# A change to a kernel

A Trainium2 kernel in raw Bass. Each change is traced through the code before it is run; then its result is given, and at the end why.

## The inputs

From the reference program:

~~~python
D_MODEL = 1024
BATCH = 1
SEQ = 512
DEPTH = 1
GRID_W = 64
CTX_LEN = 256
N_MOD = 6
NORM_EPS = 1e-6
FOURIER_GROUPS = 4
FOURIER_GROUP_DIM = 64
FOURIER_WIDTH = FOURIER_GROUPS * FOURIER_GROUP_DIM
DIFF_HEADS = 6
DIFF_HEAD_DIM = 64
DIFF_VALUE_DIM = 2 * DIFF_HEAD_DIM
DIFF_QK_WIDTH = DIFF_HEADS * 2 * DIFF_HEAD_DIM
DIFF_V_WIDTH = DIFF_HEADS * DIFF_VALUE_DIM
IN_WIDTH = FOURIER_WIDTH + 2 * DIFF_QK_WIDTH + DIFF_V_WIDTH
MIX_WIDTH = FOURIER_WIDTH + DIFF_V_WIDTH
QUERY_BLOCK = 128
ROPE_BASE = 10000.0
ROPE_AXIS_DIM = DIFF_HEAD_DIM // 2
N_EXPERTS = 64
TOP_K = 8
N_EXPERT_GROUPS = 8
TOP_K_GROUPS = 4
D_EXPERT = 256
ROUTED_SCALE = 2.5
EXPERT_BLOCK = 128
kernel_name = "hybrid_fourier_diffattn_moe_dit"
_drawn_inputs = setup_inputs
def setup_inputs(seed: int = 0) -> dict:
    key = jax.random.key(seed)
    ks = jax.random.split(key, 26)
    def nrm(k, shape, scale):
        return jax.random.normal(k, shape, jnp.float32) * scale
    def gain(k, shape):
        return 1.0 + 0.1 * jax.random.normal(k, shape, jnp.float32)
    d = D_MODEL
    return {
        "x": nrm(ks[0], (BATCH, SEQ, d), 1.0),
        "c": nrm(ks[1], (BATCH, d), 1.0),
        "ctx": nrm(ks[2], (BATCH, CTX_LEN, d), 1.0),
        "c_ctx": nrm(ks[3], (d,), 1.0),
        "w_mod": nrm(ks[4], (DEPTH, d, N_MOD * d), d ** -0.5),
        "b_mod": nrm(ks[5], (DEPTH, N_MOD * d), 0.02),
        "g_attn_pre": gain(ks[6], (DEPTH, d)),
        "g_attn_post": gain(ks[7], (DEPTH, d)),
        "w_in": nrm(ks[8], (DEPTH, d, IN_WIDTH), d ** -0.5),
        "w_fourier": nrm(ks[9], (DEPTH, FOURIER_GROUPS, FOURIER_GROUP_DIM, FOURIER_GROUP_DIM), FOURIER_GROUP_DIM ** -0.5),
        "lambda_q1": nrm(ks[10], (DEPTH, DIFF_HEAD_DIM), 0.1),
        "lambda_k1": nrm(ks[11], (DEPTH, DIFF_HEAD_DIM), 0.1),
        "lambda_q2": nrm(ks[12], (DEPTH, DIFF_HEAD_DIM), 0.1),
        "lambda_k2": nrm(ks[13], (DEPTH, DIFF_HEAD_DIM), 0.1),
        "g_subln": gain(ks[14], (DEPTH, DIFF_VALUE_DIM)),
        "w_out": nrm(ks[15], (DEPTH, MIX_WIDTH, d), MIX_WIDTH ** -0.5),
        "g_ffn_pre": gain(ks[16], (DEPTH, d)),
        "g_ffn_post": gain(ks[17], (DEPTH, d)),
        "w_router": nrm(ks[18], (DEPTH, d, N_EXPERTS), d ** -0.5),
        "router_bias": nrm(ks[19], (DEPTH, N_EXPERTS), 0.01),
        "w_gate": nrm(ks[20], (DEPTH, N_EXPERTS, d, D_EXPERT), d ** -0.5),
        "w_up": nrm(ks[21], (DEPTH, N_EXPERTS, d, D_EXPERT), d ** -0.5),
        "w_down": nrm(ks[22], (DEPTH, N_EXPERTS, D_EXPERT, d), D_EXPERT ** -0.5),
        "ws_gate": nrm(ks[23], (DEPTH, d, D_EXPERT), d ** -0.5),
        "ws_up": nrm(ks[24], (DEPTH, d, D_EXPERT), d ** -0.5),
        "ws_down": nrm(ks[25], (DEPTH, D_EXPERT, d), D_EXPERT ** -0.5),
    }
def setup_inputs(seed=0):
    import zlib
    import numpy as np
    out = dict(_drawn_inputs(seed))
    spreads = {}
    factors = {}
    for name, (base, spread) in spreads.items():
        noise = np.random.default_rng([zlib.crc32(name.encode()), seed]).standard_normal(out[name].shape)
        drawn = base * np.exp(spread * noise) if base else spread * noise
        out[name] = jnp.asarray(drawn.astype(out[name].dtype))
    for name, factor in factors.items():
        out[name] = (out[name] * factor).astype(out[name].dtype)
    return out
~~~

## The kernel

This version passes the check below. Parts that the changes do not touch are left out, as marked.

~~~python
import math
from contextlib import ExitStack
import concourse.bass as bass
from concourse import mybir
F32 = mybir.dt.float32
I32 = mybir.dt.int32
U32 = mybir.dt.uint32
ALU = mybir.AluOpType
ACT = mybir.ActivationFunctionType
AX = mybir.AxisListType.X
P = 128
D = 1024
KC = D // P
NLAT, NCTX = 512, 256
NT = NLAT // P
# ... lines 16 to 18 left out
HEADS, HD = 6, 64
VD = 2 * HD
QKW = HEADS * VD
NE, TOPK, NGRP, TOPG = 64, 8, 8, 4
# ... lines 23 to 28 left out
UNITS = HEADS * NT
U = 4
MAXOV = NLAT * TOPK // P - 1
TURNS = NE // U + MAXOV
SPAN, SPANS = 6, 8
assert SPAN * SPANS >= TURNS - 1
NB = (TURNS + 1) * U
SKIP = 100000.0
GU_W = KC * DE
WBUF = 3 * GU_W
# ... lines 39 to 41 left out
C_ID, C_TRI, C_IOTA, C_LT, C_V, C_CC, C_SC = 0, 128, 256, 448, 512, 544, 672
C_MAP = 800
C_ROW = 802
C_ALL = 803
def at(index, size):
    return slice(index, index + size) if isinstance(index, int) else bass.ds(index, size)
# ... lines 48 to 50 left out
def build(nc, A):
    ctx = ExitStack()
    sb = lambda name, shape, dt=F32: ctx.enter_context(nc.sbuf_tensor(name, shape, dt))
    sem = lambda name: ctx.enter_context(nc.semaphore(name))
    with ctx:
# ... lines 56 to 60 left out
        freg = sb("freg", [P, 2560])
        grow = sb("grow", [P, 2, D])
        const = sb("const", [P, C_ALL])
# ... lines 64 to 67 left out
        gain = sb("gain", [P, 4, KC])
        modc = sb("modc", [P, 6, KC, 2])
        scl1 = sb("scl1", [P, KC, 2])
        rowc = sb("rowc", [P, 4, KC])
# ... lines 72 to 77 left out
        take = sb("take", [P, U], I32)
        put = sb("put", [P, U, 4], I32)
        ps = ctx.enter_context(nc.psum_tensor("ps", [P, 8, 512], F32))
# ... lines 81 to 89 left out
        qreg = heap[:, 0:2 * WBUF]
# ... lines 91 to 98 left out
        gsum, rank, idxf, skf, wkf, pf, bf = (rt[:, 1792 + 32 * i:1824 + 32 * i] for i in range(7))
        slots = rt[:, 0:5 * NB].bitcast(I32).rearrange("p (b k) -> p b k", k=5)
        steer = rt[0:1, 1408:1408 + NB + 3].bitcast(I32)
        table = rt[:, 1024:1024 + 2 * NB]
# ... lines 103 to 126 left out
        iota = const[:, C_IOTA:C_IOTA + NB]
# ... lines 128 to 131 left out
        dve_step, pool_step = sem("dve_step"), sem("pool_step")
# ... lines 133 to 136 left out
        mod_done, mod_ready = sem("mod_done"), sem("mod_ready")
# ... lines 138 to 149 left out
        pv_done, o_copied, o_square, o_rms, o_normed = sem("pv_done"), sem("o_copied"), sem("o_square"), sem("o_rms"), sem("o_normed")
        ot_done, ot_out = sem("ot_done"), sem("ot_out")
        rowc_ready, row_done = sem("rowc_ready"), sem("row_done")
# ... lines 153 to 159 left out
        place_ready, places, table_copied, table_spread, xg_zero = (
            sem(n) for n in ("place_ready", "places", "table_copied", "table_spread", "xg_zero"))
        hot_ready, hot_used, slots_ready, steer_ready = sem("hot_ready"), sem("hot_used"), sem("slots_ready"), sem("steer_ready")
        sgu_done, s_gate, s_up, s_mid, smt_done, smt_out, sy_done, sy_out = (
            sem(n) for n in ("sgu_done", "s_gate", "s_up", "s_mid", "smt_done", "smt_out", "sy_done", "sy_out"))
        w_in = [sem(f"w_in{s}") for s in range(U)]
        take_ready, put_ready = sem("take_ready"), sem("put_ready")
# ... lines 167 to 190 left out
        def item_landed(eng, name):
            i = place[name]
            eng.wait_ge(item_in[i % NFRONT], 16 * (i // NFRONT + 1))
# ... lines 194 to 239 left out
        def proj_plan():
# ... lines 241 to 243 left out
            for i, (c, t) in enumerate(proj_units):
# ... lines 245 to 248 left out
                if rope:
# ... lines 250 to 276 left out
                    def pool_step_(e, c=c, width=width, slot=slot, n=n_rope):
# ... lines 278 to 280 left out
                        e.tensor_tensor(a, a, b, ALU.add).then_inc(rope_sum, 1)
# ... lines 282 to 326 left out
        def _(sp):
            col = lambda a: a.rearrange("(p c) -> p c", c=KC)
            sp.dma_start(colc[:, 0], col(A["c"][0])).then_inc(cond_in, 16)
            sp.dma_start(colc[:, 1], col(A["c_ctx"])).then_inc(cond_in, 16)
            sp.dma_start(const[:], A["consts"]).then_inc(const_in, 16)
            xl = A["x"][0].rearrange("(t p) n -> t p n", p=P)
            xc = A["ctx"][0].rearrange("(t p) n -> t p n", p=P)
            for t in range(NCT):
                sp.dma_start(xctx[:, t], xc[t]).then_inc(x_in[t], 16)
            for t in range(NT):
                sp.dma_start(xres[:, t], xl[t]).then_inc(x_in[NCT + t], 16)
            for i, (name, _, _) in enumerate(items):
                if i >= NFRONT:
                    _, used, count = items[i - NFRONT]
                    sp.wait_ge(used, count)
                for dst, src in source(name):
                    sp.dma_start(dst, src).then_inc(item_in[i % NFRONT], 16)
                if name == "shd":
                    break
            for t in range(NT):
                sp.wait_ge(h2_ready, t + 1)
                sp.dma_start(h2_dram[t * P:(t + 1) * P, :], h2[:, t % 2]).then_inc(h2_stored[t % 2], 16)
            def load_expert(s, e):
                v = gate_up(wbuf(s))
                sp.dma_start(v[:, 0], A["w_gate"][0, e].rearrange("(p c) n -> p c n", c=KC)).then_inc(w_in[s], 16)
                sp.dma_start(v[:, 1], A["w_up"][0, e].rearrange("(p c) n -> p c n", c=KC)).then_inc(w_in[s], 16)
# ... lines 353 to 363 stand in the diff
                with sp.If(q * SPAN + 1 < turns):
                    with sp.Fori(1, SPAN + 1) as i:
                        g = (q * SPAN + i).with_bounds(min_val=1, max_val=TURNS - 1)
                        with sp.If(g < turns):
                            for u in range(U):
                                code = [sp.value_load(steer[0:1, at(u * (NB // U) + g - i, 1)], min_val=0,
                                                      max_val=2 * (NE // U) - 1) for i in range(2)]
                                sp.wait_ge(dn_done, g * U + (u - U + 1))
                                with sp.If((code[0] >> 1) > (code[1] >> 1)):
                                    e = (code[0] >> 1).with_bounds(min_val=1, max_val=NE // U - 1) * U + u
                                    v = gate_up(wbuf(u))
                                    for k, name in enumerate(("w_gate", "w_up")):
                                        w = A[name][0].rearrange("e (p c) n -> p e (c n)", c=KC)
                                        sp.dma_start(v[:, k].rearrange("p c n -> p (c n)").unsqueeze(1),
                                                     w[:, bass.ds(e, 1)]).then_inc(w_in[u], 16)
                                    w = A["w_down"][0].rearrange("e (c p) n -> p e c n", c=2)
                                    sp.dma_start(down(wbuf(u)).unsqueeze(1), w[:, bass.ds(e, 1)]).then_inc(w_in[u], 16)
            sp.wait_ge(moe_done, 1)
            yv = y_dram.rearrange("(t p k) (h n) -> t h p k n", p=P, k=TOPK, h=2)
            for c in range(2 * NT):
                if c >= RBUFS:
                    sp.wait_ge(r_red, c - RBUFS + 1)
                sp.dma_start(ranks(c), yv[c // 2, c % 2]).then_inc(r_in[c], 16)
            for t in range(NT):
                for x in r_fin:
                    sp.wait_ge(x, t + 1)
                sp.dma_start(A["out"][0, t * P:(t + 1) * P, :], shy[:, t]).then_inc(stored, 16)
            sp.wait_ge(stored, 16 * NT)
            for s in h2_stored:
                sp.wait_ge(s, 16 * NT // 2)
        @block.scalar
        def _(act):
            col = lambda a: a.rearrange("(p c) -> p c", c=KC)
            small = [(bmod[:], A["b_mod"][0].rearrange("(m p c) -> p m c", m=6, c=KC)),
                     (gain[:, 0], col(A["g_attn_pre"][0])), (gain[:, 1], col(A["g_attn_post"][0])),
                     (gain[:, 2], col(A["g_ffn_pre"][0])), (gain[:, 3], col(A["g_ffn_post"][0])),
# ... lines 400 to 411 left out
            for t in range(NCT + NT):
                act.wait_ge(x_in[t], 16)
                src = xctx[:, t] if t < NCT else xres[:, t - NCT]
                act.activation(xn[:, t], src, ACT.Square, accum_out=nrm[:, 0, t:t + 1]).then_inc(squares, 1)
# ... lines 416 to 423 left out
            act.wait_ge(mod_ready, 3)
            for c in range(KC):
                act.wait_ge(hctx_raw, c + 1)
                act.activation(hT[:, c, 0:NCTX], hT[:, c, 0:NCTX], ACT.Identity,
                               bias=modc[:, 0, c, 1:2], scale=scl1[:, c, 1:2]).then_inc(hctx_ready, 1)
# ... lines 429 to 438 left out
            def exps(n, h, qt):
                need(act, at_done, n - 1)
                for m in range(2):
                    act.wait_ge(nmax[m], n + 1)
                    act.activation(prob[:, qt % 2, m], psf[:, 1024 * m:1024 * m + NTOK], ACT.Exp,
                                   bias=stat[:, qt, m:m + 1], accum_out=stat[:, qt, 2 + m:3 + m]).then_inc(exped[m], 1)
# ... lines 445 to 447 left out
            def square(n, qt):
                act.wait_ge(pv_done, n + 1)
                act.wait_ge(combined, n + 1)
                act.activation(osb[:, qt % 2], ps[:, 6, 0:VD], ACT.Copy, scale=stat[:, qt, 4:5]).then_inc(o_copied, 1)
                act.wait_ge(o_copied, n + 1)
                act.activation(junk, osb[:, qt % 2], ACT.Square, accum_out=stat[:, qt, 7:8]).then_inc(o_square, 1)
            def ot_evac(n, h, qt):
                act.wait_ge(ot_done, n + 1)
                act.activation(mixT[:, at((2 + h) * NLAT + qt * P, P)], ps[:, 7, 0:P], ACT.Copy,
                               scale=gsub[:, 1:2]).then_inc(ot_out, 1)
# ... lines 458 to 491 left out
            for t in range(NT):
# ... lines 493 to 498 left out
                act.activation(sq, xres[:, t], ACT.Square, accum_out=nrm[:, 0, 10 + t:11 + t]).then_inc(x1_square, 1)
# ... lines 500 to 577 left out
        def _(pe):
            mm = nc.tensor.matmul
            def modulation(m):
                item_landed(pe, f"mod{m}0")
                if m >= 2:
                    pe.wait_ge(mod_ready, m - 1 if m < 4 else m)
                w = [item(f"mod{m}{h}").rearrange("p (k n) -> p k n", k=4) for h in range(2)]
                for k in range(KC):
                    if k == 4:
                        item_landed(pe, f"mod{m}1")
                    for g in range(4):
                        last = mm(ps[32 * g:32 * g + 32, 6 + m % 2, 0:256], silc[:, k],
                                  w[k // 4][:, k % 4, 256 * g:256 * g + 256], start=(k == 0), stop=(k == KC - 1))
                last.then_inc(mod_done, 1)
# ... lines 592 to 625 left out
            for i, (c, t) in enumerate(proj_units):
# ... lines 627 to 630 left out
                for k in range(KC):
# ... lines 632 to 635 left out
                    last = mm(ps[:, i % 4], hT[:, k, t * P:(t + 1) * P], w[:, k], start=(k == 0), stop=(k == KC - 1))
                last.then_inc(proj_done, 1)
                if i == 0:
                    pe.wait_ge(wbd_in, 64)
                    for j in range(2):
                        for s in range(2):
                            last = mm(ps[:, 7, (2 * j + s) * P:(2 * j + s + 1) * P],
                                      const[:, (C_CC, C_SC)[s]:(C_CC, C_SC)[s] + P], wbd[:, j], start=True, stop=True)
# ... lines 644 to 648 left out
            pe.wait_ge(roped, sum(1 for s, _ in plan_proj["free"] if s is roped))
            pe.wait_ge(turn_out, n_turn)
            pe.wait_ge(bd_ready, 1)
            for t in range(NT):
                for j in range(2):
                    last = mm(ps[:, t, 256 * j:256 * j + 256], FT[:, j, t * P:(t + 1) * P],
                              bd[:, j].rearrange("p s n -> p (s n)"), start=True, stop=True)
                last.then_inc(g_done, 1)
            item_landed(pe, "dft")
            dft = item("dft").rearrange("p (s t n) -> p s t n", s=2, t=NT)
            pe.wait_ge(g_ready, NT)
            for j in range(2):
                for t in range(NT):
                    for s in range(2):
# ... lines 663 to 669 stand in the diff
                    pe.wait_ge(q_staged, n + 1)
                need(pe, exped[m], n)
                mm(ps[:, 2 * m], qz[:, qt % 2, m], kT[:, at(h * NTOK, 512)], start=True, stop=True)
                mm(ps[:, 2 * m + 1, 0:256], qz[:, qt % 2, m], kT[:, at(h * NTOK + 512, 256)],
                   start=True, stop=True).then_inc(s_done[m], 1)
            def values(n, h, qt):
                pe.wait_ge(at_out[0], n + 1)
                pe.wait_ge(at_out[1], n + 1)
                need(pe, o_copied, n)
                for k in range(NCT + NT):
                    last = mm(ps[:, 6, 0:VD], aT[:, qt % 2, k * P:(k + 1) * P], vt[:, k, at(h * VD, VD)],
# ... lines 681 to 690 left out
            def turn_out_rows(n, qt):
                pe.wait_ge(o_normed, n + 1)
                need(pe, ot_out, n)
                nc.tensor.transpose(ps[:, 7, 0:P], onrm[:, qt % 2], ident).then_inc(ot_done, 1)
            def pe_unit(h, u):
# ... lines 696 to 699 left out
                    turn_probs(n - 2, (u - 2) % 4)
                scores(n, h, u, 1)
                if not first or u >= 3:
                    values(n - 3, h - (1 if u < 3 else 0), (u - 3) % 4)
# ... lines 704 to 710 stand in the diff
                for u in range(NT):
                    pe_unit(h, u)
            turn_probs(UNITS - 2, 2)
            values(UNITS - 3, HEADS - 1, 1)
            turn_out_rows(UNITS - 4, 0)
            turn_probs(UNITS - 1, 3)
            values(UNITS - 2, HEADS - 1, 2)
            turn_out_rows(UNITS - 3, 1)
# ... lines 719 to 724 stand in the diff
                if i >= 2:
                    pe.wait_ge(row_out[half], i // 2)
                for c in range(4):
                    last = mm(ps[:, 4 + half, c * P:(c + 1) * P],
                              rowc[:, r, 4 * half + c:4 * half + c + 1].broadcast_to([P, P]), ident,
                              start=True, stop=True)
# ... lines 731 to 737 stand in the diff
                if t:
                    pe.wait_ge(h2t_act, t)
                    pe.wait_ge(h2t_dve, t)
                else:
# ... lines 742 to 744 left out
                    last = nc.tensor.transpose(ps[:, 4 + c // 4, (c % 4) * P:(c % 4 + 1) * P],
                                               h2[:, t % 2].rearrange("p (j c) -> p j c", c=KC)[:, :, c], ident)
                last.then_inc(h2t_done, 1)
            for t in range(NT):
# ... lines 749 to 754 stand in the diff
                last.then_inc(wo_done, 1)
                if t >= 2:
                    turn_h2(t - 2)
            turn_h2(NT - 2)
# ... lines 759 to 761 left out
            for t in range(NT):
                for k in range(KC):
                    last = mm(ps[:, 7, t * NE:(t + 1) * NE], hT2[:, k, t * P:(t + 1) * P], wrt[:, k],
# ... lines 765 to 767 left out
            item_landed(pe, "shd")
            gu = item("shgu").rearrange("p (w c n) -> p w c n", w=2, c=KC)
            dn = item("shd")[:, 0:GU_W].rearrange("p (c n) -> p c n", c=2)
            def shared_gu(t):
                pe.wait_ge(*((s_up, t - 1) if t >= 2 else (y_scaled, NT)))
                for k in range(KC):
                    last = mm(ps[:, t % 2], hT2[:, k, t * P:(t + 1) * P], gu[:, :, k], start=(k == 0), stop=(k == KC - 1))
                last.then_inc(sgu_done, 1)
            def shared_down(t):
                pe.wait_ge(s_mid, t + 1)
                if t:
                    pe.wait_ge(smt_out, t)
                v = hmid[:, t % 2].rearrange("p (j c) -> p j c", c=2)
                for c in range(2):
                    last = nc.tensor.transpose(ps[:, 6, c * P:(c + 1) * P], v[:, :, c], ident)
                last.then_inc(smt_done, 1)
                pe.wait_ge(smt_out, t + 1)
                if t:
                    pe.wait_ge(sy_out, t)
                for n in range(2):
                    for c in range(2):
                        last = mm(ps[:, 2 + n], hmT[:, t % 2, c], dn[:, c, n * 512:(n + 1) * 512],
                                  start=(c == 0), stop=(c == 1))
# ... lines 791 to 797 stand in the diff
                mm(ps[:, 4, t * NE:(t + 1) * NE], tri, mask[:, t], start=True, stop=(t == 0))
                for s in range(t):
                    mm(ps[:, 4, t * NE:(t + 1) * NE], ones[:], mask[:, s], start=False, stop=(s == t - 1))
            for t in range(NT):
# ... lines 802 to 811 stand in the diff
                ph, bvw = hot(t)
                for k in range(TOPK):
# ... lines 814 to 829 stand in the diff
                    last = nc.tensor.transpose(ps[:, 4 + c // 4, (c % 4) * P:(c % 4 + 1) * P],
                                               xg[:, s].rearrange("p (j c) -> p j c", c=KC)[:, :, c], ident)
                last.then_inc(xt_done, 1)
            def pe_block(g, u):
                b = g * U + u
                first = isinstance(g, int) and b == 0
                code = pe.value_load(steer[0:1, at(u * (NB // U) + g, 1)], min_val=0, max_val=2 * (NE // U) - 1)
                if not first:
                    before = pe.value_load(steer[0:1, code_before(g, u)], min_val=0, max_val=2 * (NE // U) - 1)
                pe.wait_ge(w_in[u], 48 + 48 * (code >> 1))
# ... lines 840 to 843 left out
                def gate_up_half(a):
                    for k in range(KC):
                        for f in range(2):
                            last = mm(halves(u % 2)[64 * f:64 * f + 64, a], xgT[:, u % 2, k, 64 * a:64 * a + 64],
                                      gu[:, :, k, P * f:P * f + P], start=(k == 0), stop=(k == KC - 1))
                    return last
                with pe.If((code & 1) > 0):
# ... lines 851 to 857 left out
            def code_before(g, u):
                return at((u - 1) % U * (NB // U) + (g if u else g - 1), 1)
# ... lines 860 to 880 left out
            def pe_ending(g):
                code = pe.value_load(steer[0:1, code_before(g, 0)], min_val=0, max_val=2 * (NE // U) - 1)
# ... lines 883 to 885 left out
            pe.wait_ge(slots_ready, 1)
# ... lines 887 to 901 left out
        def _(dve):
            steps = [0]
            def link(ins):
                steps[0] += 1
                ins.then_inc(dve_step, 1)
                dve.wait_ge(dve_step, steps[0])
# ... lines 908 to 910 left out
            for t in range(NCT + NT):
# ... lines 912 to 914 left out
                dve.tensor_scalar(xn[:, t], src, nrm[:, 2, t:t + 1], None, ALU.mult).then_inc(xn_ready, 1)
# ... lines 916 to 918 left out
            def modulation_out(m):
                dve.wait_ge(mod_done, m + 1)
                rows, cols = grow[:, 0, 0:256], grow[:, 0, 256:512]
                link(dve.tensor_copy(rows.rearrange("p (c j) -> p c j", c=KC),
                                     ps[:, 6 + m % 2, 0:256].rearrange("p (j c) -> p c j", c=KC)))
                link(dve.transpose(cols, rows))
                dve.tensor_tensor(modc[:, m], cols.rearrange("p (c s) -> p c s", c=KC)[:, :, 0:2],
                                  bmod[:, m].unsqueeze(2).broadcast_to([P, KC, 2]), ALU.add).then_inc(mod_ready, 1)
                dve.wait_ge(mod_ready, m + 1 if m < 2 else m + 2)
            dve.wait_ge(small_in, 16 * NSMALL)
            modulation_out(0)
            modulation_out(1)
            dve.wait_ge(mod_ready, 2)
            dve.scalar_tensor_tensor(scl1[:], modc[:, 1], 1.0, gain[:, 0].unsqueeze(2).broadcast_to([P, KC, 2]),
                                     ALU.add, ALU.mult).then_inc(mod_ready, 1)
            dve.wait_ge(mod_ready, 3)
            for c in range(KC):
                dve.wait_ge(hlat_raw, c + 1)
                dve.tensor_scalar(hT[:, c, NCTX:], hT[:, c, NCTX:], scl1[:, c, 0:1], modc[:, 0, c, 0:1],
                                  ALU.mult, ALU.add).then_inc(hlat_ready, 1)
            dve.wait_ge(late_in, 16 * NLATE)
            for i in range(2):
                last = dve.tensor_tensor_reduce(out=junk[:, i * HD:(i + 1) * HD], in0=lamv[:, 2 * i], in1=lamv[:, 2 * i + 1],
                                                scale=1.0, scalar=0.0, op0=ALU.mult, op1=ALU.add,
                                                accum_out=lam[:, i:i + 1])
# ... lines 944 to 947 left out
            dve.scalar_tensor_tensor(lam[:, 4:5], lam[:, 3:4], -LAM0, lam[:, 2:3], ALU.add, ALU.subtract)
            dve.tensor_scalar(gsub[:, 1:2], gsub[:, 0:1], 1.0 - LAM0, None, ALU.mult).then_inc(setup, 1)
            for step in plan_proj["dve"]:
                step(dve)
# ... lines 952 to 964 stand in the diff
                dve.wait_ge(dve_step, att0 + k + 1 + n * N_LINK)
            att0 = steps[0]
            def at_evac(n, qt):
                dve.wait_ge(at_done, n + 1)
                dve.tensor_copy(aT[:, qt % 2, 512:768], ps[:, 5, 0:256]).then_inc(at_out[1], 1)
            def dve_unit(h, u):
# ... lines 971 to 982 left out
                alink(dve.scalar_tensor_tensor(st[:, 6:7], st[:, 2:3], lam[:, 4:5], st[:, 5:6], ALU.mult, ALU.mult), n, 1)
                dve.scalar_tensor_tensor(prob[:, u % 2, 0], prob[:, u % 2, 1], st[:, 6:7], prob[:, u % 2, 0],
                                         ALU.mult, ALU.add).then_inc(combined, 1)
# ... lines 986 to 988 left out
            with dve.Fori(1, HEADS) as h:
                for u in range(NT):
                    dve_unit(h, u)
# ... lines 992 to 997 stand in the diff
                dve.tensor_copy(row_dst.rearrange("p (j c) -> p c j", c=KC)[:, 4:8],
                                ps[:, 5].rearrange("p (c j) -> p c j", c=4)).then_inc(row_out[1], 1)
            for half in range(2):
# ... lines 1001 to 1005 left out
            for t in range(NT):
# ... lines 1007 to 1010 left out
                dve.scalar_tensor_tensor(tmp1, psf[:, b * 512:b * 512 + D], nrm[:, 2, 6 + t:7 + t], grow[:, 0],
                                         ALU.mult, ALU.mult).then_inc(y_scaled, 1)
                dve.wait_ge(y_scaled, t + 1)
                dve.tensor_tensor(xres[:, t], xres[:, t], tmp1, ALU.add).then_inc(x1_ready, 1)
# ... lines 1015 to 1018 left out
                dve.scalar_tensor_tensor(h2[:, t % 2], xres[:, t], nrm[:, 2, 10 + t:11 + t], srow[:, 0],
                                         ALU.mult, ALU.mult).then_inc(h_scaled, 1)
# ... lines 1021 to 1026 left out
            sel, selm, selr, wn, sslot = (rt[:, 512 + 256 * i:768 + 256 * i] for i in range(5))
            t4 = lambda v: v.rearrange("p (t e) -> p t e", t=NT)
            t48 = lambda v: v.rearrange("p (t g e) -> p t g e", t=NT, g=NGRP)
            m8 = qreg[:, WBUF:WBUF + 256].rearrange("p (t g k) -> p t g k", t=NT, g=NGRP)
            cmp1, cmp2 = qreg[:, WBUF + 256:WBUF + 512], qreg[:, WBUF + 512:WBUF + 768]
            v8, idx = qreg[:, WBUF + 768:WBUF + 800], qreg[:, WBUF + 800:WBUF + 832].bitcast(U32)
# ... lines 1033 to 1042 left out
            link(dve.tensor_tensor(t4(sel), t4(sc), rbias[:].unsqueeze(1).broadcast_to([P, NT, NE]), ALU.add))
            for t in range(NT):
                for g in range(NGRP):
                    last = dve.max(out=m8[:, t, g], in_=sel[:, t * NE + g * GE:t * NE + (g + 1) * GE])
            link(last)
            g3 = gsum.rearrange("p (t g) -> p t g", t=NT)
            link(dve.tensor_tensor(g3, m8[:, :, :, 0], m8[:, :, :, 1], ALU.add))
# ... lines 1050 to 1052 left out
            link(dve.tensor_tensor(t48(cmp2), other, own, ALU.is_equal))
            earlier = const[:, C_LT:C_LT + 64].unsqueeze(1).broadcast_to([P, NT, 64])
            link(dve.tensor_tensor(t4(cmp2), t4(cmp2), earlier, ALU.mult))
            link(dve.tensor_tensor(cmp1, cmp1, cmp2, ALU.add))
            link(dve.tensor_reduce(rank, cmp1.rearrange("p (g k) -> p g k", k=NGRP), AX, ALU.add))
            link(dve.tensor_scalar(rank, rank, float(TOPG), -1e30, ALU.is_ge, ALU.mult))
            link(dve.tensor_tensor(selm.rearrange("p (g e) -> p g e", e=GE), sel.rearrange("p (g e) -> p g e", e=GE),
                                   rank.unsqueeze(2).broadcast_to([P, NT * NGRP, GE]), ALU.add))
            for t in range(NT):
                last = dve.max(out=v8[:, 8 * t:8 * t + 8], in_=selm[:, t * NE:(t + 1) * NE])
            link(last)
            for t in range(NT):
                dve.max_index(idx[:, 8 * t:8 * t + 8], v8[:, 8 * t:8 * t + 8], selm[:, t * NE:(t + 1) * NE])
            for t in range(NT):
                last = dve.match_replace(selr[:, t * NE:(t + 1) * NE], v8[:, 8 * t:8 * t + 8],
                                         selm[:, t * NE:(t + 1) * NE], -3e38)
            link(last)
            dve.tensor_tensor(mask, selm, selr, ALU.not_equal).then_inc(mask_ready, 1)
            dve.tensor_copy(idxf, idx)
            dve.wait_ge(mask_ready, 1)
            link(dve.tensor_tensor(selr, sc, mask, ALU.mult))
            link(dve.tensor_reduce(small[:, 0:4], t4(selr), AX, ALU.add))
            link(dve.tensor_scalar(small[:, 4:8], small[:, 0:4], 1e-20, None, ALU.add))
# ... lines 1076 to 1081 stand in the diff
            link(dve.scalar_tensor_tensor(nb, ps[:, 5, 0:NE], float(3 * P), nb, ALU.is_gt, ALU.add))
            lane = lambda v, u: v.rearrange("p (j u) -> p u j", u=U)[:, u]
            for u in range(U):
                last = dve.tensor_tensor_scan(lane(bend, u), ones[:, 0:NE // U], lane(nb, u), 0.0, ALU.mult, ALU.add)
            link(last)
            link(dve.tensor_tensor(base, bend, nb, ALU.subtract))
# ... lines 1088 to 1102 stand in the diff
            dve.tensor_scalar(ints[:, 96:128], ints[:, 0:32], 8, 256 - U, ALU.logical_shift_right, ALU.bitwise_and)
            link(dve.tensor_scalar(ints[:, 64:96], ints[:, 0:32], 5, 7 * U, ALU.logical_shift_right, ALU.bitwise_and))
            link(dve.tensor_tensor(intl, intl, ints[:, 96:128], ALU.bitwise_or))
            dve.tensor_copy(pf, ints[:, 32:64])
            dve.tensor_tensor(bf, intl, ints[:, 64:96], ALU.add).then_inc(place_ready, 1)
            dve.wait_ge(place_ready, 1)
            for t in range(NT):
                if t >= 2:
                    dve.wait_ge(hot_used, t - 1)
# ... lines 1112 to 1114 left out
                for k in range(TOPK):
                    i = t * TOPK + k
                    dve.tensor_scalar(bvw[:, k, 0:NB], iota[:, 0:NB], bf[:, i:i + 1], const[:, C_V + i:C_V + i + 1],
                                      ALU.is_equal, ALU.mult)
                    last = dve.tensor_scalar(bvw[:, k, NB:2 * NB], iota[:, 0:NB], bf[:, i:i + 1], wkf[:, i:i + 1],
                                             ALU.is_equal, ALU.mult)
                last.then_inc(hot_ready, 1)
            link(dve.tensor_scalar(cmp3, bend, const[:, C_ROW:C_ROW + 1], None, ALU.is_le))
            link(dve.tensor_reduce(small[:, 32:32 + U], cmp3.rearrange("p (j u) -> p u j", u=U), AX, ALU.add))
            link(dve.tensor_reduce(small[0:1, 43:44], bend[0:1, NE - U:NE], AX, ALU.max))
            dve.tensor_scalar(small[0:1, 40:41], small[0:1, 43:44], -1.0, None, ALU.add)
# ... lines 1126 to 1131 stand in the diff
            emp, rowf = freg[:, 512:512 + NB], freg[:, 704:704 + NB]
            emp2, rowf2 = (freg[:, 896 + 384 * i:896 + 384 * i + 2 * NB].rearrange("p (a n) -> p a n", a=2) for i in range(2))
            link(dve.tensor_scalar(emp, table[:, 0:NB], 0.0, SKIP, ALU.is_equal, ALU.mult))
# ... lines 1135 to 1147 stand in the diff
            link(dve.scalar_tensor_tensor(rowf2, tv, 2.0, emp2, ALU.mult, ALU.add))
# ... lines 1149 to 1160 stand in the diff
            def dve_block(g, u):
                b = g * U + u
                first = isinstance(g, int) and b == 0
                take_tokens(b + 2, (u + 2) % U)
# ... lines 1165 to 1167 left out
                dve.tensor_tensor(two(hmid[:, u % 2]), halves(u % 2)[:, :, 1], two(gsil[:, u % 2]), ALU.mult)\
# ... lines 1169 to 1172 left out
            def y_evac(g, u):
                dve.wait_ge(dn_done, g * U + u)
                need(dve, y_out[(u - 1) % 2], done_scatters(g, u))
                dve.wait_ge(put_ready, g * U + u)
# ... lines 1177 to 1184 stand in the diff
            dve.wait_ge(steer_ready, 1)
            turns = dve.value_load(steer[0:1, NB:NB + 1], min_val=0, max_val=TURNS - 1) + 1
            with dve.Fori(0, SPANS) as q:
                with dve.If(q * SPAN + 1 < turns):
                    with dve.Fori(1, SPAN + 1) as i:
                        g = (q * SPAN + i).with_bounds(min_val=1, max_val=TURNS - 1)
                        with dve.If(g < turns):
# ... lines 1192 to 1194 left out
            def gate_half(t):
                dve.wait_ge(r_rms, t + 1)
                link(dve.scalar_tensor_tensor(dve_part(shy, t), dve_part(shy, t), nrm[:, 2, 14 + t:15 + t],
                                              dve_part(grow, 1), ALU.mult, ALU.mult))
                dve.tensor_tensor(dve_part(shy, t), dve_part(shy, t), dve_part(xres, t), ALU.add).then_inc(r_fin[1], 1)
            for c in range(2 * NT):
# ... lines 1201 to 1203 left out
                dve.tensor_reduce(rsum(c), ranks(c).rearrange("p k n -> p n k"), AX, ALU.add).then_inc(r_red, 1)
# ... lines 1205 to 1208 left out
        def _(pool):
            steps = [0]
            def link(ins):
                steps[0] += 1
                ins.then_inc(pool_step, 1)
                pool.wait_ge(pool_step, steps[0])
            link(pool.memset(mhalf[:], -0.5))
            def rms(i, ready):
                link(pool.tensor_scalar(nrm[:, 1, i:i + 1], nrm[:, 0, i:i + 1], 1.0 / D, EPS, ALU.mult, ALU.add))
# ... lines 1218 to 1256 left out
            o_rms_(UNITS - 3, 1)
            o_rms_(UNITS - 2, 2)
            o_rms_(UNITS - 1, 3)
            steps[0] += UNITS
            for t in range(NT):
# ... lines 1262 to 1266 left out
                pool.tensor_tensor(h2[:, t % 2], h2[:, t % 2], srow[:, 1], ALU.add).then_inc(h2_ready, 1)
            for t in range(NT):
# ... lines 1269 to 1272 left out
                pool.tensor_tensor(hmid[:, t % 2], gsil[:, t % 2], sreg[:, 1024 + (t % 2) * DE:1024 + (t % 2) * DE + DE],
                                   ALU.mult).then_inc(s_mid, 1)
# ... lines 1275 to 1278 left out
            for t in range(NT):
                if t >= 2:
                    pool.wait_ge(hot_used, t - 1)
                ph, _ = hot(t)
                for k in range(TOPK):
                    last = pool.tensor_scalar(ph[:, k], iota[:, 0:P], pf[:, t * TOPK + k:t * TOPK + k + 1], None, ALU.is_equal)
                last.then_inc(places, 1)
            def code_of(g, lane):
                return pool.value_load(steer[0:1, at(lane * (NB // U) + g, 1)], min_val=0, max_val=2 * (NE // U) - 1)
            def gather(b, u, code):
                pool.wait_ge(take_ready, b + 1)
                pool.sem_inc(pool_tick, 1)
# ... lines 1291 to 1300 stand in the diff
                ahead = code_of(g + (u + 2) // U, (u + 2) % U)
                if not first:
                    before = code_of(g if u else g - 1, (u - 1) % U)
                pool.wait_ge(xt_done, b + 1)
                gather(b + 2, u + 2, ahead)
                if not first:
                    scatter(b, u, before)
            def scatter(b, u, code):
# ... lines 1309 to 1312 left out
                rows = lambda a, n: pool.indirect_dma_start(
# ... lines 1314 to 1316 left out
                    bounds_check=2 * NLAT * TOPK - 1, oob_is_err=False).then_inc(y_out[(u - 1) % 2], 16)
                rows(0, P)
                with pool.If((code & 1) > 0):
                    rows(1, P)
                with pool.If((code & 1) < 1):
# ... lines 1322 to 1331 stand in the diff
            turns = pool.value_load(steer[0:1, NB:NB + 1], min_val=0, max_val=TURNS - 1) + 1
            with pool.Fori(0, SPANS) as q:
                with pool.If(q * SPAN + 1 < turns):
                    with pool.Fori(1, SPAN + 1) as i:
                        g = (q * SPAN + i).with_bounds(min_val=1, max_val=TURNS - 1)
                        with pool.If(g < turns):
                            for u in range(U):
                                pool_block(g, u)
            scatter(turns * U, 0, code_of(turns - 1, U - 1))
            counts = [pool.value_load(steer[0:1, NB + 1 + i:NB + 2 + i], min_val=0, max_val=16 * U * TURNS)
# ... lines 1342 to 1345 left out
            for t in range(NT):
                for h in range(2):
                    pool.wait_ge(r_red, 2 * t + h + 1)
                    pool.tensor_tensor(part(t, h), part(t, h), rsum(2 * t + h), ALU.add).then_inc(r_sum, 1)
# ... lines 1350 to 1352 left out
                pool.tensor_tensor(pool_part(shy, t), pool_part(shy, t), pool_part(grow, 1), ALU.mult).then_inc(r_gated, 1)
                pool.wait_ge(r_gated, t + 1)
                pool.tensor_tensor(pool_part(shy, t), pool_part(shy, t), pool_part(xres, t), ALU.add)\
                    .then_inc(r_fin[0], 1)
_OUT = ((1, NLAT, D), "float32")
def shape_tables():
# ... lines 1359 to 1363 left out
    c[:, C_IOTA:C_IOTA + NB] = np.arange(NB)
# ... lines 1365 to 1400 left out
~~~

## The check

Each version is built for the chip and then run in the instruction-level simulator with its race detector on. The run must end, and the outputs must be finite and agree with the reference within bounds. A version can fail by a data race, a semaphore race, a deadlock, NaN or inf, wrong values, a read of memory that it has not written, or a refusal by the build. The simulator fills memory that was never written with NaN and refuses most reads of bytes that still belong to an earlier tile. The race detector takes semaphore waits and drains, with what follows from them, as order. Queue order serves between TensorE's matmuls and transposes, except in the row-tile case below; on another engine it does not order a compute instruction's write after an earlier compute instruction's read, whatever the distance. It also counts as data races, when nothing orders them, two engines on one PSUM bank and 32-partition quadrant, reads included; two matmuls from different row tiles of one tiling mode into one bank and quadrant; and two Pool instructions in which different Q7 cores both read or both write the same 16 partitions, the cores being counted from each operand's start partition. A wait on an engine's compute instruction covers its earlier compute instructions. Most reads of SBUF or PSUM bytes last written under another tensor's name are refused, padding included.

## Change 1, to the kernel above

~~~diff
--- before.py
+++ after.py
@@ -353,11 +353,11 @@
                 sp.dma_start(down(wbuf(s)), A["w_down"][0, e].rearrange("(c p) n -> p c n", c=2)).then_inc(w_in[s], 16)
             load_expert(0, 0)
             load_expert(1, 1)
+            sp.wait_ge(hot_used, NT)
+            load_expert(2, 2)
             sp.wait_ge(sgu_done, NT)
             sp.wait_ge(sy_done, NT)
             load_expert(3, 3)
-            sp.wait_ge(hot_used, NT)
-            load_expert(2, 2)
             sp.wait_ge(steer_ready, 1)
             turns = sp.value_load(steer[0:1, NB:NB + 1], min_val=0, max_val=TURNS - 1) + 1
             with sp.Fori(0, SPANS) as q:
@@ -663,7 +663,7 @@
                         last = mm(ps[:, 4 + j], fg[:, t, j, s], dft[:, s, t], start=(t == 0 and s == 0),
                                   stop=(t == NT - 1 and s == 1))
                 last.then_inc(fmix_done, 1)
-            for m in range(2, 6):
+            for m in range(2, 4):
                 modulation(m)
             def scores(n, h, qt, m):
                 if m == 0:
@@ -704,7 +704,7 @@
                 if not first:
                     turn_out_rows(n - 4, u)
             pe.wait_ge(fmix_ready, 2)
-            pe.wait_ge(mod_ready, 7)
+            pe.wait_ge(mod_ready, 5)
             for u in range(NT):
                 pe_unit(0, u)
             with pe.Fori(1, HEADS) as h:
@@ -719,6 +719,10 @@
             values(UNITS - 1, HEADS - 1, 3)
             turn_out_rows(UNITS - 2, 2)
             turn_out_rows(UNITS - 1, 3)
+            pe.wait_ge(o_copied, UNITS)
+            modulation(4)
+            pe.wait_ge(ot_out, UNITS)
+            modulation(5)
             pe.wait_ge(rowc_ready, 1)
             for i in range(8):
                 r, half = i // 2, i % 2
@@ -731,7 +735,6 @@
                 last.then_inc(row_done, 1)
             pe.wait_ge(ot_out, UNITS)
             item_landed(pe, "wo0")
-            item_landed(pe, "wo1")
             w = [item(f"wo{n}").rearrange("p (c n) -> p c n", c=MIXC) for n in range(2)]
             def turn_h2(t):
                 pe.wait_ge(h2_ready, t + 1)
@@ -749,6 +752,8 @@
                 if t >= 2:
                     pe.wait_ge(y_scaled, t - 1)
                 for n in range(2):
+                    if t == 0 and n == 1:
+                        item_landed(pe, "wo1")
                     for c in range(MIXC):
                         last = mm(ps[:, 2 * (t % 2) + n], mixTv[:, c, t * P:(t + 1) * P], w[n][:, c],
                                   start=(c == 0), stop=(c == MIXC - 1))
@@ -791,7 +796,6 @@
                 last.then_inc(sy_done, 1)
             shared_gu(0)
             shared_gu(1)
-            shared_down(0)
             pe.wait_ge(mask_ready, 1)
             mask = rt[:, 256:512].rearrange("p (t e) -> p t e", t=NT)
             for t in range(NT):
@@ -802,10 +806,9 @@
                 last = mm(ps[:, 5, 0:NE], ones[:], mask[:, t], start=(t == 0), stop=(t == NT - 1))
             last.then_inc(pos_done, 1)
             shared_gu(2)
+            shared_gu(3)
+            shared_down(0)
             shared_down(1)
-            shared_gu(3)
-            shared_down(2)
-            shared_down(3)
             for t in range(NT):
                 pe.wait_ge(hot_ready, t + 1)
                 pe.wait_ge(places, t + 1)
@@ -814,16 +817,18 @@
                     last = mm(ps[:, 7, 0:2 * NB], ph[:, k], bvw[:, k], start=(t == 0 and k == 0),
                               stop=(t == NT - 1 and k == TOPK - 1))
                 last.then_inc(hot_used, 1)
+            shared_down(2)
             pe.wait_ge(table_copied, 1)
             for a in range(2):
                 for n in range(2):
                     mm(ps[64 * n:64 * n + 64, 4 + a, 0:2 * NB], ident[:, 64 * a:64 * a + 64], table,
                        start=True, stop=True)
-            mm(ps[0:1, 6, 0:NB], const[:, C_MAP + 1:C_MAP + 2], table[:, 0:NB], start=True, stop=True)
+            mm(ps[0:1, 0, 0:NB], const[:, C_MAP + 1:C_MAP + 2], table[:, 0:NB], start=True, stop=True)
             for u in range(U):
-                last = mm(ps[0:1, 6, NB + u * (NB // U):NB + (u + 1) * (NB // U)], freg[:, 224 + u:225 + u],
+                last = mm(ps[0:1, 0, NB + u * (NB // U):NB + (u + 1) * (NB // U)], freg[:, 224 + u:225 + u],
                           ident[:, 0:NB // U], start=True, stop=True)
             last.then_inc(table_spread, 1)
+            shared_down(3)
             def turn_x(n, s, k):
                 pe.wait_ge(xg_in[s], 16 * (k + 1))
                 for c in range(KC):
@@ -952,13 +957,8 @@
             for t in range(1, NT, 2):
                 dve.wait_ge(g_done, t + 1)
                 dve.tensor_copy(fg[:, t].rearrange("p j s n -> p (j s n)"), ps[:, t]).then_inc(g_ready, 1)
-            for m in range(2, 6):
+            for m in range(2, 4):
                 modulation_out(m)
-            dve.wait_ge(mod_ready, 7)
-            dve.tensor_tensor(rowc[:, 0], modc[:, 2, :, 0], gain[:, 1], ALU.mult)
-            dve.scalar_tensor_tensor(rowc[:, 1], modc[:, 4, :, 0], 1.0, gain[:, 2], ALU.add, ALU.mult)
-            dve.tensor_copy(rowc[:, 2], modc[:, 3, :, 0])
-            dve.tensor_tensor(rowc[:, 3], modc[:, 5, :, 0], gain[:, 3], ALU.mult).then_inc(rowc_ready, 1)
             N_LINK = 2
             def alink(ins, n, k):
                 ins.then_inc(dve_step, 1)
@@ -992,6 +992,13 @@
             steps[0] += N_LINK * UNITS
             at_evac(UNITS - 2, 2)
             at_evac(UNITS - 1, 3)
+            for m in range(4, 6):
+                modulation_out(m)
+            dve.wait_ge(mod_ready, 7)
+            dve.tensor_tensor(rowc[:, 0], modc[:, 2, :, 0], gain[:, 1], ALU.mult)
+            dve.scalar_tensor_tensor(rowc[:, 1], modc[:, 4, :, 0], 1.0, gain[:, 2], ALU.add, ALU.mult)
+            dve.tensor_copy(rowc[:, 2], modc[:, 3, :, 0])
+            dve.tensor_tensor(rowc[:, 3], modc[:, 5, :, 0], gain[:, 3], ALU.mult).then_inc(rowc_ready, 1)
             for i in range(1, 8, 2):
                 dve.wait_ge(row_done, i + 1)
                 row_dst = (grow[:, 0], srow[:, 0], srow[:, 1], grow[:, 1])[i // 2]
@@ -1076,6 +1083,15 @@
             link(dve.reciprocal(small[:, 8:12], small[:, 4:8]))
             link(dve.tensor_scalar(small[:, 12:16], small[:, 8:12], ROUTED_SCALE, None, ALU.mult))
             link(dve.tensor_tensor(t4(wn), t4(selr), small[:, 12:16].unsqueeze(2).broadcast_to([P, NT, NE]), ALU.mult))
+            pick = qreg[:, WBUF + 1024:WBUF + 1024 + 2 * NT * TOPK * NE].rearrange("p (i e) -> p i e", e=NE)
+            def pick_chosen(table_, out, j):
+                for i in range(NT * TOPK):
+                    t = i // TOPK
+                    last = dve.scalar_tensor_tensor(pick[:, 2 * i + j], iota[:, 0:NE], idxf[:, i:i + 1],
+                                                    table_[:, t * NE:(t + 1) * NE], ALU.is_equal, ALU.mult,
+                                                    accum_out=out[:, i:i + 1])
+                link(last)
+            pick_chosen(wn, wkf, 1)
             dve.wait_ge(pos_done, 1)
             link(dve.tensor_scalar(nb, ps[:, 5, 0:NE], float(P), 1.0, ALU.is_gt, ALU.add))
             link(dve.scalar_tensor_tensor(nb, ps[:, 5, 0:NE], float(2 * P), nb, ALU.is_gt, ALU.add))
@@ -1088,15 +1104,7 @@
             pos = ps[:, 4, 0:256]
             link(dve.scalar_tensor_tensor(t4(sslot), base.unsqueeze(1).broadcast_to([P, NT, NE]), 1024.0, t4(pos),
                                           ALU.mult, ALU.add))
-            pick = qreg[:, WBUF + 1024:WBUF + 1024 + 2 * NT * TOPK * NE].rearrange("p (i e) -> p i e", e=NE)
-            for t in range(NT):
-                for k in range(TOPK):
-                    i = t * TOPK + k
-                    for j, (table_, out) in enumerate(((sslot, skf), (wn, wkf))):
-                        last = dve.scalar_tensor_tensor(pick[:, 2 * i + j], iota[:, 0:NE], idxf[:, i:i + 1],
-                                                        table_[:, t * NE:(t + 1) * NE], ALU.is_equal, ALU.mult,
-                                                        accum_out=out[:, i:i + 1])
-            link(last)
+            pick_chosen(sslot, skf, 0)
             link(dve.tensor_copy(ints[:, 0:32], skf))
             dve.tensor_scalar(ints[:, 32:64], ints[:, 0:32], P - 1, None, ALU.bitwise_and)
             dve.tensor_scalar(intl, idx.bitcast(I32), U - 1, None, ALU.bitwise_and)
@@ -1126,6 +1134,9 @@
             dve.tensor_scalar(small[0:1, 41:42], small[0:1, 43:44], 32.0 * U // 2, None, ALU.mult)
             link(dve.tensor_scalar(small[0:1, 42:43], small[0:1, 43:44], 16.0 * U // 2, 16.0, ALU.mult, ALU.add))
             link(dve.tensor_copy(steer[:, NB:NB + 3], small[0:1, 40:43]))
+            slots_flat = slots.rearrange("p b k -> p (b k)")
+            def take_tokens(b, u):
+                dve.tensor_copy(take[:, u:u + 1], slots_flat[:, at(b * 5, 1)]).then_inc(take_ready, 1)
             dve.wait_ge(hot_used, NT)
             dve.tensor_copy(table, ps[:, 7, 0:2 * NB]).then_inc(table_copied, 1)
             dve.wait_ge(table_copied, 1)
@@ -1135,13 +1146,15 @@
             link(dve.scalar_tensor_tensor(rowf, table[:, 0:NB], -1.0, emp, ALU.add, ALU.add))
             rowi = freg[:, 1664:1664 + NB].bitcast(I32)
             link(dve.tensor_copy(rowi, rowf))
-            dve.tensor_scalar(slots[:, :, 0], rowi, 3, None, ALU.logical_shift_right)
+            link(dve.tensor_scalar(slots[:, :, 0], rowi, 3, None, ALU.logical_shift_right))
+            take_tokens(0, 0)
+            take_tokens(1, 1)
             dve.wait_ge(table_spread, 1)
             tv, tw = ps[:, 4:6, 0:NB], ps[:, 4:6, NB:2 * NB]
             e2 = freg[0:1, 1856:1856 + NB]
-            link(dve.tensor_scalar(e2, ps[0:1, 6, NB:2 * NB], float(NE // U - 1), 2.0, ALU.min, ALU.mult))
+            link(dve.tensor_scalar(e2, ps[0:1, 0, NB:2 * NB], float(NE // U - 1), 2.0, ALU.min, ALU.mult))
             by_lane = lambda v: v.rearrange("p (u t) -> p u t", u=U)
-            dve.scalar_tensor_tensor(by_lane(steer[:, 0:NB]), ps[0:1, 6, 0:NB].rearrange("p (t u) -> p u t", u=U), 0.0,
+            dve.scalar_tensor_tensor(by_lane(steer[:, 0:NB]), ps[0:1, 0, 0:NB].rearrange("p (t u) -> p u t", u=U), 0.0,
                                      by_lane(e2), ALU.is_gt, ALU.add).then_inc(steer_ready, 1)
             dve.tensor_copy(slots.bitcast(F32)[:, :, 3:5].rearrange("p b a -> p a b"), tw)
             link(dve.tensor_scalar(emp2, tv, 0.0, SKIP, ALU.is_equal, ALU.mult))
@@ -1149,12 +1162,9 @@
             dve.tensor_scalar(slots[:, :, 1:3].rearrange("p b a -> p a b"), rowf2, const[:, C_MAP + 1:C_MAP + 2], -2.0,
                               ALU.add, ALU.add).then_inc(slots_ready, 1)
             dve.wait_ge(slots_ready, 1)
-            def take_tokens(b, u):
-                dve.tensor_copy(take[:, u:u + 1], slots_flat[:, at(b * 5, 1)]).then_inc(take_ready, 1)
             def take_rows(g, u):
                 need(dve, y_out[u % 2], g * (32 * U // 2) + 32 * ((u - 4) // 2 + 1))
                 dve.tensor_copy(put[:, u], slots_flat[:, at((g * U + u) * 5 + 1, 4)]).then_inc(put_ready, 1)
-            slots_flat = slots.rearrange("p b k -> p (b k)")
             def x_evac(n, s):
                 dve.wait_ge(xt_done, n + 1)
                 dve.tensor_copy(xgT[:, s, 4:8], ps[:, 5].rearrange("p (c n) -> p c n", c=4)).then_inc(xt_dve, 1)
@@ -1177,8 +1187,6 @@
                 w = put[:, (u - 1) % U, 3:4].bitcast(F32)
                 dve.tensor_scalar(yb[:, (u - 1) % 2, 512:1024], ps[:, 3], w, None, ALU.mult).then_inc(y_dve, 1)
             dve.wait_ge(sy_out, NT)
-            take_tokens(0, 0)
-            take_tokens(1, 1)
             x_evac(0, 0)
             for u in range(U):
                 dve_block(0, u)
@@ -1291,10 +1299,13 @@
                 rows = lambda n: pool.indirect_dma_start(
                     xg[0:n, u % 2], None, h2_dram[:], bass.IndirectOffsetOnAxis(take[0:n, u % U:u % U + 1], 0),
                     bounds_check=NLAT - 1, oob_is_err=False).then_inc(xg_in[u % 2], 16)
-                with pool.If((code & 1) > 0):
+                if code is None:
                     rows(P)
-                with pool.If((code & 1) < 1):
-                    rows(P // 2)
+                else:
+                    with pool.If((code & 1) > 0):
+                        rows(P)
+                    with pool.If((code & 1) < 1):
+                        rows(P // 2)
             def pool_block(g, u):
                 b = g * U + u
                 first = isinstance(g, int) and b == 0
@@ -1322,10 +1333,9 @@
                     rows(1, 2)
             for s in h2_stored:
                 pool.wait_ge(s, 16 * NT // 2)
+            gather(0, 0, None)
+            gather(1, 1, None)
             pool.wait_ge(steer_ready, 1)
-            pool.wait_ge(slots_ready, 1)
-            gather(0, 0, code_of(0, 0))
-            gather(1, 1, code_of(0, 1))
             for u in range(U):
                 pool_block(0, u)
             pool.wait_ge(steer_ready, 1)
~~~

### Trace

1. Hunks in order.
 - SP: `load_expert(2, 2)` now waits only `hot_used` and precedes the shared-expert waits and `load_expert(3, 3)`.
 - PE: modulations 2 and 3 stay before attention, and the `mod_ready` wait drops from 7 to 5. Modulations 4 and 5 (banks 6, 7) move after the last `turn_out_rows`. The `wo1` landing wait moves to t=0, n=1.
 - PE shared expert: new order gu0, gu1, position matmuls, gu2, gu3, down0, down1, hot, down2, spread, down3. The spread row moves from bank 6 to bank 0.
 - DVE: `modulation_out(4..5)` and `rowc` move after attention. The `wn` pick precedes `pos_done`. `take_tokens(0)` and `(1)` move before `table_spread`. The `e2` and steer reads use bank 0.
 - Pool: gathers 0 and 1 use 128 rows, with no steer or slots wait.

2. `mod_ready` count. Increments: m0→1, m1→2, `scl1`→3, m2→4, m3→5, m4→6, m5→7. PE waits 5 before attention, so the DVE reads of bank 6 (m2) and bank 7 (m3) are complete. `modulation(4)` waits 4 and `modulation(5)` waits 5, both already met. DVE waits `m + 2`, giving 6 and 7. The counts agree.

3. Can modulation 4 hit an unread bank 6? ACT reads `ps[:, 6, 0:VD]` and increments `o_copied`; PE waits `o_copied` ≥ UNITS = 24. Bank 7 is read by `ot_evac`; PE waits `ot_out` ≥ 24 before modulation 5. DVE reads bank 6 while PE writes bank 7, which are different banks. Closed.

4. DVE step counting. `att0 = steps[0]` is taken after fewer links, and `alink` is relative to it. `steps[0] += N_LINK * UNITS` precedes the moved `modulation_out`, so its `link` waits continue from the right total. Closed.

5. Scratch `grow[:, 0, 0:512]`. It is now written after attention, and later by the gain rows. The rows need `row_done`, which needs `rowc_ready`, which DVE increments after `mod_ready` ≥ 7. Both scratch uses come first. Rewriting `rows` for m=5 follows a link on the transpose, and rewriting `cols` follows `mod_ready` ≥ 6. The row matmuls use banks 4 and 5, whose last readers passed `at_out` ≥ 24 inside `values(UNITS - 1)`. Closed.

6. Item ring. SP loads in order, each load waiting for the item NFRONT earlier. Is a load needed by attention stuck behind mod4? Attention's printed PE lines call no `item_landed`; later items (`wo0`, `wo1`, `shgu`, `shd`) are needed only after modulation 5. The item list, and the placement of `silc` and `bmod`, are left out. `wo1` is first read at n=1 of t=0, right after its wait. Closed on the printed lines.

7. Shared expert order, for deadlock. gu(2) waits `s_up` ≥ 1 and gu(3) waits `s_up` ≥ 2; both need only gu0 and gu1 on PE. down(0) waits `s_mid` ≥ 1, and down(1) waits `s_mid` ≥ 2, `smt_out` ≥ 1 and `sy_out` ≥ 1. Pool issues all four `s_mid` products before `places`, and hot waits `places`. With two `hmid` slots, products 2 and 3 need transposes 0 and 1, which are down(0) and down(1), both before hot. Product 3 also needs gu(3), also before hot. down(2) and down(3) have no `hmid` product waiting on them. PE and Pool form no cycle.

8. The ACT order of up and down evacuations lies in left-out lines. An ACT that evacuates down(0) before up(1) would block gu(3), since down(0) now follows gu(3). An ACT that evacuates one tile behind, up0, up1, out0, up2, out1, up3, out2, out3, satisfies every wait: out1 needs down(1), issued before hot, and up3 then releases the last product. The old order gu0, gu1, down0 matches that form. Nothing printed decides it.

9. Bank 0 for the spread. Last users of bank 0: gu(2), read by gate and up of t=2. PE passes `shared_down(2)`, which waits `s_mid` ≥ 3; that product reads `gsil` and the up copy for t=2, the results of those bank-0 reads. Bank 1 holds gu(3) and is untouched. Bank 6, which down(3) may still be using, no longer carries the steer row. Columns 0:192 and 192+48u up to 384 fit in 512, and each group is one complete start/stop matmul on disjoint columns, so clearing flags loses nothing.

10. Next writer of bank 0: the expert blocks. PE waits `slots_ready` before them, and DVE increments that after the `e2` and steer reads. The same wait protects the reads of banks 4 and 5. Interleaving down(2) after hot touches banks 6, 2 and 3, while the hot accumulation in bank 7 has ended. Closed.

11. `pick_chosen(wn, wkf, 1)` early. `wn` is linked. `idxf` is copied before the linked `selr`, and a wait on an engine's compute instruction covers its earlier compute instructions. `wkf` is rt[1920:1952]; `sslot` is rt[1536:1792], `table` rt[1024:1408], so neither overwrites it. Both calls end with a link, and even and odd `pick` rows are disjoint. `table` overlaps `wn` (1280:1536), but it is written after `hot_used`, past both picks. The places of `nb`, `bend` and `base` are left out; `bend` outlives the old pick, so it is outside that area.

12. `take_tokens` early. `slots[:, :, 0]` is now linked, then offsets 0 and 5 of `slots_flat` are copied. These bytes are final; later writes touch columns 1:3 and 3:5 only. Values are small integers, exact through fp32 (SKIP gives about 12500). `take_ready` still counts 1, 2, then `b + 3`.

13. Gather of 128 rows without a code. Rows past the block's tokens hold about 12500, above `NLAT - 1`, with `oob_is_err=False`, so they are skipped. One DMA adds 16 in either form, matching `16 * (k + 1)`. `h2_dram` is complete because of the `h2_stored` waits. Does Pool still need `slots_ready`? Its code reads use `steer`, guarded by `steer_ready`, and scatters use `put_ready`.

14. Gathers 0 and 1 formerly followed `sy_out` ≥ NT through `take_ready`; now they can overlap down(2) and down(3). That is unsafe only if `xg` shares bytes with shared-expert data. Its declaration and its zeroing are left out, so this remains open without evidence of a conflict.

15. SP load 2. `hot_used` ≥ 4 comes after all hot reads, and after the picks through `hot_ready`. It no longer waits for `sy_done`, so `shd` must lie outside `wbuf(2)`. The old `load_expert(3, 3)` alone waited `sgu_done` and `sy_done`, and the old load 2 added `hot_used`, which fits wbuf(3) over the shared weights and wbuf(2) over the hot data. The exact layout is left out. No cycle: PE reaches `hot_used` without load 3.

16. Weighing. No printed line yields a certain fault. The riskiest new access is the bank-0 spread, closed by `s_mid` ≥ 3 in `shared_down(2)` and `slots_ready` before the blocks. Remaining risk is a race through hidden placement (`xg`, `wbuf(2)`, `silc`), then the ACT order. The forecast is a pass.

Verdict before the run: it passes the check (chance of passing: 77 in 100).

### Result

The version passed the check.

## Why change 1 passed

A near version failed with a data race:

~~~text
PsumBankConflict: PSUM bank conflict (core 0): DVE READ(ps) and the earlier PE WRITE(ps) both use PSUM bank 6, partitions 0-31, and nothing orders them: the earlier instruction is PE instruction #1219 and engine DVE is only synchronized with PE instructions through #1217.
Prior Instruction I-2285 :  PE Matmult out=[dt.float32@ps_set+3200:[[4096, 128], [1, 128]]] in=[dt.float32@const_set:[[803, 128], [1, 128]], dt.float32@sreg_set+2305:[[3072, 128], [2, 128]]] start_tensor_calc=True stop_tensor_calc=True is_transpose=True tile_size=(128, 128) tile_position=(0, 0)  update:S[smt_done]++1
[cut]
~~~

From that version to this one:

~~~diff
--- before.py
+++ after.py
@@ -824,7 +824,7 @@
                     mm(ps[64 * n:64 * n + 64, 4 + a, 0:2 * NB], ident[:, 64 * a:64 * a + 64], table,
                        start=True, stop=True)
-            mm(ps[0:1, 6, 0:NB], const[:, C_MAP + 1:C_MAP + 2], table[:, 0:NB], start=True, stop=True)
+            mm(ps[0:1, 0, 0:NB], const[:, C_MAP + 1:C_MAP + 2], table[:, 0:NB], start=True, stop=True)
             for u in range(U):
-                last = mm(ps[0:1, 6, NB + u * (NB // U):NB + (u + 1) * (NB // U)], freg[:, 224 + u:225 + u],
+                last = mm(ps[0:1, 0, NB + u * (NB // U):NB + (u + 1) * (NB // U)], freg[:, 224 + u:225 + u],
                           ident[:, 0:NB // U], start=True, stop=True)
             last.then_inc(table_spread, 1)
@@ -1153,7 +1153,7 @@
             tv, tw = ps[:, 4:6, 0:NB], ps[:, 4:6, NB:2 * NB]
             e2 = freg[0:1, 1856:1856 + NB]
-            link(dve.tensor_scalar(e2, ps[0:1, 6, NB:2 * NB], float(NE // U - 1), 2.0, ALU.min, ALU.mult))
+            link(dve.tensor_scalar(e2, ps[0:1, 0, NB:2 * NB], float(NE // U - 1), 2.0, ALU.min, ALU.mult))
             by_lane = lambda v: v.rearrange("p (u t) -> p u t", u=U)
-            dve.scalar_tensor_tensor(by_lane(steer[:, 0:NB]), ps[0:1, 6, 0:NB].rearrange("p (t u) -> p u t", u=U), 0.0,
+            dve.scalar_tensor_tensor(by_lane(steer[:, 0:NB]), ps[0:1, 0, 0:NB].rearrange("p (t u) -> p u t", u=U), 0.0,
                                      by_lane(e2), ALU.is_gt, ALU.add).then_inc(steer_ready, 1)
             dve.tensor_copy(slots.bitcast(F32)[:, :, 3:5].rearrange("p b a -> p a b"), tw)
~~~

The riskiest spot is the steering row. This version issues `shared_down(3)` right after `last.then_inc(table_spread, 1)`, and its two transposes write bank 6 while DVE, released by `table_spread`, reads the steering values. The near version kept those values in bank 6. Its message names the pair: the earlier PE write is #1219, ps+3200 = 6·512+128, the c=1 transpose, updating `smt_done`; DVE is synchronized only through #1217. The differing lines put the row in bank 0, as in `mm(ps[0:1, 0, 0:NB]`, and both DVE reads follow it.

Bank 0 is free by then. Its last contents, `shared_gu(2)`, fed the product behind `s_mid` 3, and `shared_down(2)` waits for that before the spread. `shared_down(3)` writes banks 6, 2 and 3 only. PE's `slots_ready` wait, met after both steering reads, precedes the expert blocks.

The deciding rule is two engines on one bank and quadrant with no order between them: the message reports it, and the Trainium skill's PSUM page calls it a hardware error on trn2, reads included. The kernel before the change used bank 6 safely because all four `shared_down` calls preceded the hot matmuls, so no transpose followed the spread until after `slots_ready`. Bank 0 on a chip: not run.

The trace in hindsight. The forecast was right. Step 9 decided it: it saw that down(3) may be using bank 6, that the steering row had left it, and that `s_mid` ≥ 3 frees bank 0; step 10 closed the later writer. Rechecked: NB = 192, lanes of 48 ending at column 384; `wkf` rt[1920:1952]; final `mod_ready` 7. Steps 6, 8, 11, 14 and 15 rested partly on left-out lines (item list, ACT order, the places of `nb`, `bend` and `base`, `xg`, weight layout). The pass settles those doubts for the simulator's checks only; step 8's ACT order was a guess about form, and the pass shows only that no deadlock arose.

To carry over. When PE work is moved behind a semaphore that releases another engine's PSUM read, compare the banks the moved work writes with the banks still being read, and check that the replacement bank's last reader is waited for before it is rewritten.
